# Residual stream parked in DRAM between the second norm and the output projection, and regrouped value-cache products in the sample attention

A Trainium2 kernel in Tile, reviewed for correctness before it was run.

## The reference

~~~python
import jax, jax.numpy as jnp
from jax import lax
import numpy as np
D_MODEL = 1024
BATCH = 1
SEQ = 512
DEPTH = 1
DEC_BATCH = 8
DEC_SEQ = 4
PAST_LEN = 2048
PAGE_SIZE = 128
MIX_WIDTH = D_MODEL
HEAD_DIM = 64
N_ATT_HEADS = (MIX_WIDTH // 2) // HEAD_DIM
ATT_WIDTH = N_ATT_HEADS * HEAD_DIM
N_ML_HEADS = 4
ML_WIDTH = MIX_WIDTH - ATT_WIDTH
ML_DK = ML_WIDTH // N_ML_HEADS
ML_DV = ML_DK
DILATED_PATTERNS = ((128, 1), (512, 4), (2048, 16))
MAX_WINDOW = 2048
ROPE_THETA = 10000.0
D_FF = 256 * ((8 * D_MODEL // 3 + 255) // 256)
ML_CHUNK = 128
NORM_EPS = 1e-6
IN_WIDTH = 3 * ATT_WIDTH + 4 * ML_WIDTH + 2 * N_ML_HEADS
kernel_name = "hymba_dilated_swa_mlstm_macaron_step"
def _rmsnorm(x, g):
    xf = x.astype(jnp.float32)
    y = xf * lax.rsqrt(jnp.mean(xf * xf, axis=-1, keepdims=True) + NORM_EPS)
    return (y * g.astype(jnp.float32)).astype(x.dtype)
def _rope(x, pos):
    half = HEAD_DIM // 2
    inv = ROPE_THETA ** (-jnp.arange(half, dtype=jnp.float32) / half)
    ang = pos.astype(jnp.float32)[:, None] * inv[None, :]
    cos = jnp.cos(ang)[None, :, None, :]
    sin = jnp.sin(ang)[None, :, None, :]
    xf = x.astype(jnp.float32)
    x1, x2 = xf[..., :half], xf[..., half:]
    return jnp.concatenate([x1 * cos - x2 * sin, x1 * sin + x2 * cos], axis=-1).astype(x.dtype)
def _swiglu(x, w_gate, w_up, w_down):
    return (jax.nn.silu(x @ w_gate) * (x @ w_up)) @ w_down
def _project(h, pos, w_in, q_gain, k_gain):
    B, T, _ = h.shape
    z = h @ w_in
    widths = (ATT_WIDTH,) * 3 + (ML_WIDTH,) * 4 + (N_ML_HEADS,) * 2
    idx = [sum(widths[:i + 1]) for i in range(len(widths) - 1)]
    aq, ak, av, mq, mk, mv, mo, mi, mf = jnp.split(z, idx, axis=-1)
    aq = _rope(_rmsnorm(aq.reshape(B, T, N_ATT_HEADS, HEAD_DIM), q_gain), pos)
    ak = _rope(_rmsnorm(ak.reshape(B, T, N_ATT_HEADS, HEAD_DIM), k_gain), pos)
    av = av.reshape(B, T, N_ATT_HEADS, HEAD_DIM)
    mq = mq.reshape(B, T, N_ML_HEADS, ML_DK)
    mk = mk.reshape(B, T, N_ML_HEADS, ML_DK) * (ML_DK ** -0.5)
    mv = mv.reshape(B, T, N_ML_HEADS, ML_DV)
    return aq, ak, av, mq, mk, mv, mo, mi, mf
def _merge_by_denominator(outs, lses):
    wts = jax.nn.softmax(jnp.stack(lses, 0), axis=0)
    return jnp.einsum('pbth,pbthd->bthd', wts, jnp.stack(outs, 0))
def _dilated_band_prompt(q, k, v, dil, n_back):
    B, S, H, Dh = q.shape
    L = S // dil
    nb = -(-L // n_back)
    Lp = nb * n_back
    def split(t):
        t = t.reshape(B, L, dil, H, Dh).transpose(0, 2, 1, 3, 4)
        t = jnp.pad(t, ((0, 0), (0, 0), (0, Lp - L), (0, 0), (0, 0)))
        return t.reshape(B, dil, nb, n_back, H, Dh)
    def with_prev(t):
        prev = jnp.pad(t[:, :, :-1], ((0, 0), (0, 0), (1, 0), (0, 0), (0, 0), (0, 0)))
        return jnp.concatenate([prev, t], axis=3)
    qb = split(q)
    kb = with_prev(split(k))
    vb = with_prev(split(v))
    s = jnp.einsum('brnqhd,brnkhd->brnhqk', qb, kb).astype(jnp.float32) * (HEAD_DIM ** -0.5)
    i = jnp.arange(n_back)[:, None]
    j = jnp.arange(2 * n_back)[None, :]
    band = (j >= i) & (j <= i + n_back)
    blk = jnp.arange(nb)[:, None, None]
    valid = band[None] & ((blk > 0) | (j[None] >= n_back))
    s = jnp.where(valid[None, None, :, None], s, -jnp.inf)
    m = jnp.max(s, axis=-1, keepdims=True)
    p = jnp.exp(s - m)
    den = jnp.sum(p, axis=-1, keepdims=True)
    o = jnp.einsum('brnhqk,brnkhd->brnqhd', p / den, vb.astype(jnp.float32))
    lse = (m + jnp.log(den))[..., 0]
    o = o.reshape(B, dil, Lp, H, Dh)[:, :, :L].transpose(0, 2, 1, 3, 4).reshape(B, S, H, Dh)
    lse = lse.transpose(0, 1, 2, 4, 3).reshape(B, dil, Lp, H)[:, :, :L]
    lse = lse.transpose(0, 2, 1, 3).reshape(B, S, H)
    return o, lse
def _dilated_attn_prompt(q, k, v):
    outs, lses = [], []
    for window, dil in DILATED_PATTERNS:
        o, l = _dilated_band_prompt(q, k, v, dil, window // dil)
        outs.append(o)
        lses.append(l)
    return _merge_by_denominator(outs, lses)
def _dilated_attn_sample(q, k_new, v_new, cache_k, cache_v):
    T = q.shape[1]
    Lb = cache_k.shape[1]
    kc = jnp.concatenate([cache_k, k_new.astype(cache_k.dtype)], axis=1)
    vc = jnp.concatenate([cache_v, v_new.astype(cache_v.dtype)], axis=1)
    t = jnp.arange(T)
    outs, lses = [], []
    for window, dil in DILATED_PATTERNS:
        n_back = window // dil
        j = jnp.arange(n_back + 1)
        rows = Lb + t[:, None] - dil * j[None, :]
        valid = rows >= 0
        rows = jnp.maximum(rows, 0)
        kg = kc[:, rows]
        vg = vc[:, rows]
        s = jnp.einsum('bthd,btjhd->bthj', q, kg).astype(jnp.float32) * (HEAD_DIM ** -0.5)
        s = jnp.where(valid[None, :, None, :], s, -jnp.inf)
        m = jnp.max(s, axis=-1, keepdims=True)
        p = jnp.exp(s - m)
        den = jnp.sum(p, axis=-1, keepdims=True)
        outs.append(jnp.einsum('bthj,btjhd->bthd', p / den, vg.astype(jnp.float32)))
        lses.append((m + jnp.log(den))[..., 0])
    return _merge_by_denominator(outs, lses)
def _mlstm_chunk(q, k, v, ig, lf, C, n, m):
    L = q.shape[1]
    b = jnp.cumsum(lf, axis=1).transpose(0, 2, 1)
    igt = ig.transpose(0, 2, 1)
    causal = jnp.tril(jnp.ones((L, L), dtype=bool))
    d = jnp.where(causal, b[..., :, None] - b[..., None, :] + igt[..., None, :], -jnp.inf)
    inter = b + m[..., None]
    m_t = jnp.maximum(jnp.max(d, axis=-1), inter)
    a = jnp.exp(d - m_t[..., None]) * jnp.einsum('bthk,bshk->bhts', q, k)
    w_inter = jnp.exp(inter - m_t)
    num = jnp.einsum('bhts,bshv->bthv', a, v) + jnp.einsum('bht,bthk,bhkv->bthv', w_inter, q, C)
    den = jnp.sum(a, axis=-1) + w_inter * jnp.einsum('bthk,bhk->bht', q, n)
    den = jnp.maximum(jnp.abs(den), jnp.exp(-m_t))
    h = num / den.transpose(0, 2, 1)[..., None]
    b_last = b[..., -1]
    g = b_last[..., None] - b + igt
    m_new = jnp.maximum(b_last + m, jnp.max(g, axis=-1))
    w_s = jnp.exp(g - m_new[..., None])
    w_c = jnp.exp(b_last + m - m_new)
    C_new = w_c[..., None, None] * C + jnp.einsum('bhs,bshk,bshv->bhkv', w_s, k, v)
    n_new = w_c[..., None] * n + jnp.einsum('bhs,bshk->bhk', w_s, k)
    return h, C_new, n_new, m_new
def _mlstm_prompt(q, k, v, ig, lf):
    B, S, H, Dk = q.shape
    ch = min(ML_CHUNK, S)
    nc = S // ch
    def to_chunks(a):
        return a.reshape((B, nc, ch) + a.shape[2:]).swapaxes(0, 1)
    C0 = jnp.zeros((B, H, Dk, ML_DV), jnp.float32)
    n0 = jnp.zeros((B, H, Dk), jnp.float32)
    m0 = jnp.zeros((B, H), jnp.float32)
    def step(carry, xs):
        C, n, m = carry
        h, C, n, m = _mlstm_chunk(*xs, C, n, m)
        return (C, n, m), h
    (C, n, m), hs = lax.scan(step, (C0, n0, m0), tuple(to_chunks(a) for a in (q, k, v, ig, lf)))
    return hs.swapaxes(0, 1).reshape(B, S, H, ML_DV), C, n, m
def _layer(x, pos, p, attn_cache, ml_state):
    B, T, _ = x.shape
    f32 = jnp.float32
    x = x + 0.5 * _swiglu(_rmsnorm(x, p['ffn1_norm']), p['ffn1_w_gate'], p['ffn1_w_up'], p['ffn1_w_down'])
    h = _rmsnorm(x, p['mix_norm'])
    aq, ak, av, mq, mk, mv, mo, mi, mf = _project(h, pos, p['w_in'], p['q_norm'], p['k_norm'])
    ig = mi.astype(f32) + p['b_igate'].astype(f32)
    lf = jax.nn.log_sigmoid(mf.astype(f32) + p['b_fgate'].astype(f32))
    mq, mk, mv = mq.astype(f32), mk.astype(f32), mv.astype(f32)
    if attn_cache is None:
        att = _dilated_attn_prompt(aq, ak, av)
        n_keep = min(MAX_WINDOW, T)
        att_state = (ak[:, T - n_keep:], av[:, T - n_keep:])
        hm, C, n, m = _mlstm_prompt(mq, mk, mv, ig, lf)
    else:
        att = _dilated_attn_sample(aq, ak, av, attn_cache[0], attn_cache[1])
        att_state = (ak, av)
        C0, n0, m0 = ml_state
        hm, C, n, m = _mlstm_chunk(mq, mk, mv, ig, lf, C0.astype(f32), n0.astype(f32), m0.astype(f32))
    hm = _rmsnorm(hm, p['ml_out_norm']) * jax.nn.sigmoid(mo.astype(f32)).reshape(B, T, N_ML_HEADS, ML_DV)
    mix = jnp.concatenate([att.reshape(B, T, ATT_WIDTH).astype(x.dtype),
                           hm.reshape(B, T, ML_WIDTH).astype(x.dtype)], axis=-1)
    x = x + mix @ p['w_out']
    x = x + 0.5 * _swiglu(_rmsnorm(x, p['ffn2_norm']), p['ffn2_w_gate'], p['ffn2_w_up'], p['ffn2_w_down'])
    return x, att_state, (C, n, m)
def setup_inputs(seed: int = 0) -> dict:
    key = jax.random.key(seed)
    ks = jax.random.split(key, 24)
    f32 = jnp.float32
    def nrm(k, shape, scale):
        return jax.random.normal(k, shape, f32) * scale
    def gain(k, shape):
        return 1.0 + 0.02 * jax.random.normal(k, shape, f32)
    win_buf = min(MAX_WINDOW, PAST_LEN)
    return {
        'x_prompt': nrm(ks[0], (BATCH, SEQ, D_MODEL), 1.0),
        'x_sample': nrm(ks[1], (DEC_BATCH, DEC_SEQ, D_MODEL), 1.0),
        'cache_k_win': nrm(ks[2], (DEPTH, DEC_BATCH, win_buf, N_ATT_HEADS, HEAD_DIM), 1.0),
        'cache_v_win': nrm(ks[3], (DEPTH, DEC_BATCH, win_buf, N_ATT_HEADS, HEAD_DIM), 1.0),
        'state_C': nrm(ks[4], (DEPTH, DEC_BATCH, N_ML_HEADS, ML_DK, ML_DV), 0.3),
        'state_n': nrm(ks[5], (DEPTH, DEC_BATCH, N_ML_HEADS, ML_DK), 0.3),
        'state_m': jax.random.uniform(ks[6], (DEPTH, DEC_BATCH, N_ML_HEADS), f32, 0.0, 4.0),
        'ffn1_norm': gain(ks[7], (DEPTH, D_MODEL)),
        'ffn1_w_gate': nrm(ks[8], (DEPTH, D_MODEL, D_FF), D_MODEL ** -0.5),
        'ffn1_w_up': nrm(ks[9], (DEPTH, D_MODEL, D_FF), D_MODEL ** -0.5),
        'ffn1_w_down': nrm(ks[10], (DEPTH, D_FF, D_MODEL), D_FF ** -0.5),
        'mix_norm': gain(ks[11], (DEPTH, D_MODEL)),
        'w_in': nrm(ks[12], (DEPTH, D_MODEL, IN_WIDTH), D_MODEL ** -0.5),
        'q_norm': gain(ks[13], (DEPTH, HEAD_DIM)),
        'k_norm': gain(ks[14], (DEPTH, HEAD_DIM)),
        'b_igate': nrm(ks[15], (DEPTH, N_ML_HEADS), 0.1),
        'b_fgate': jnp.linspace(3.0, 6.0, N_ML_HEADS, dtype=f32)[None, :] + nrm(ks[16], (DEPTH, N_ML_HEADS), 0.1),
        'ml_out_norm': gain(ks[17], (DEPTH, N_ML_HEADS, ML_DV)),
        'w_out': nrm(ks[18], (DEPTH, MIX_WIDTH, D_MODEL), MIX_WIDTH ** -0.5),
        'ffn2_norm': gain(ks[19], (DEPTH, D_MODEL)),
        'ffn2_w_gate': nrm(ks[20], (DEPTH, D_MODEL, D_FF), D_MODEL ** -0.5),
        'ffn2_w_up': nrm(ks[21], (DEPTH, D_MODEL, D_FF), D_MODEL ** -0.5),
        'ffn2_w_down': nrm(ks[22], (DEPTH, D_FF, D_MODEL), D_FF ** -0.5),
    }
def reference(x_prompt, x_sample, cache_k_win, cache_v_win, state_C, state_n, state_m,
              ffn1_norm, ffn1_w_gate, ffn1_w_up, ffn1_w_down, mix_norm, w_in, q_norm, k_norm,
              b_igate, b_fgate, ml_out_norm, w_out, ffn2_norm, ffn2_w_gate, ffn2_w_up, ffn2_w_down):
    pos_p = jnp.arange(x_prompt.shape[1], dtype=jnp.int32)
    pos_s = PAST_LEN + jnp.arange(x_sample.shape[1], dtype=jnp.int32)
    yp, ys = x_prompt, x_sample
    kp_l, vp_l, ks_l, vs_l = [], [], [], []
    Cp_l, np_l, mp_l, Cs_l, ns_l, ms_l = [], [], [], [], [], []
    for l in range(DEPTH):
        p = {
            'ffn1_norm': ffn1_norm[l], 'ffn1_w_gate': ffn1_w_gate[l], 'ffn1_w_up': ffn1_w_up[l],
            'ffn1_w_down': ffn1_w_down[l], 'mix_norm': mix_norm[l], 'w_in': w_in[l],
            'q_norm': q_norm[l], 'k_norm': k_norm[l], 'b_igate': b_igate[l], 'b_fgate': b_fgate[l],
            'ml_out_norm': ml_out_norm[l], 'w_out': w_out[l], 'ffn2_norm': ffn2_norm[l],
            'ffn2_w_gate': ffn2_w_gate[l], 'ffn2_w_up': ffn2_w_up[l], 'ffn2_w_down': ffn2_w_down[l],
        }
        yp, (kp, vp), (Cp, np_, mp) = _layer(yp, pos_p, p, None, None)
        ys, (ks, vs), (Cs, ns, ms) = _layer(ys, pos_s, p, (cache_k_win[l], cache_v_win[l]),
                                            (state_C[l], state_n[l], state_m[l]))
        kp_l.append(kp); vp_l.append(vp); ks_l.append(ks); vs_l.append(vs)
        Cp_l.append(Cp); np_l.append(np_); mp_l.append(mp)
        Cs_l.append(Cs); ns_l.append(ns); ms_l.append(ms)
    return (yp, ys, jnp.stack(kp_l), jnp.stack(vp_l), jnp.stack(ks_l), jnp.stack(vs_l),
            jnp.stack(Cp_l), jnp.stack(np_l), jnp.stack(mp_l),
            jnp.stack(Cs_l), jnp.stack(ns_l), jnp.stack(ms_l))
_drawn_inputs = setup_inputs
def setup_inputs(seed=0):
    import zlib
    import numpy as np
    out = dict(_drawn_inputs(seed))
    spreads = {}
    factors = {'ffn1_norm': 3.079,
     'q_norm': 26.935,
     'k_norm': 8.515,
     'b_igate': 8.0,
     'ml_out_norm': 25.181,
     'ffn2_norm': 7.66}
    for name, (base, spread) in spreads.items():
        noise = np.random.default_rng([zlib.crc32(name.encode()), seed]).standard_normal(out[name].shape)
        drawn = base * np.exp(spread * noise) if base else spread * noise
        out[name] = __import__('jax').numpy.asarray(drawn.astype(out[name].dtype))
    for name, factor in factors.items():
        out[name] = (out[name] * factor).astype(out[name].dtype)
    return out
~~~

## The kernel before

This version passed the check below.

Parts that the change does not touch are left out, as marked.

~~~python
from collections import deque
from contextlib import ExitStack
import concourse.bass as bass
import concourse.tile as tile
from concourse import mybir
from concourse._compat import with_exitstack
F32 = mybir.dt.float32
F32R = mybir.dt.float32r
AF = mybir.ActivationFunctionType
OP = mybir.AluOpType
AX = mybir.AxisListType
PSUM = bass.MemoryType.PSUM
DRAM = bass.MemoryType.DRAM
P = 128
D = 1024
S = 512
B = 8
T = 4
NS = B * T
N = S + NS
HN = N // 2
KD = D // P
FF = 2816
FP = FF // P // 2
PAST = 2048
NH = 8
HD = 64
ROW = NH * HD
NM = 4
EPS = 1e-6
NEG = -1.0e30
CH = S // P
FAR = 6
FN = FAR * 32
SW = FN + P + T
G = B * NH
V1 = P + 1
HB = B // 2
KS = float(P) ** -0.5
NT2 = 63
SPLIT_AHEAD = 2
SCORE_AHEAD = 1.5
ACC_POOL, SQ_POOL = 4, 6
SCORE_PRIO = 1
TABLES = {AF.Silu: 0, AF.Exp: 1, AF.Ln: 1, AF.Sigmoid: 2}
class Order:
    def __init__(self):
# ... lines 48 to 53 left out
        self.free = {"mm": [0.0] * 2, "aux": [0.0] * 4}
    def spawn(self, gen, prio=5, at=0.0, aux=0):
        self.threads.append([prio, len(self.threads), at, aux, None, gen])
        self.threads.sort(key=lambda h: h[0])
# ... lines 58 to 66 left out
    def runnable(self, h):
        if h[2] > self.t or (h[4] is not None and not h[4]()):
            return False
        return not h[3] or sum(f <= self.t for f in self.free["aux"]) >= h[3]
    def resume(self, h):
        self.take("aux", h[3])
# ... lines 73 to 77 left out
        y = y if isinstance(y, tuple) else (y, 0)
        h[2], h[3], h[4] = y[0], y[1], (y[2] if len(y) > 2 else None)
    def poll(self):
        again = True
# ... lines 82 to 93 left out
    def need(self, cond):
        while not cond():
            self.poll()
            if not cond():
                self.idle()
    def finish(self):
        self.poll()
        while self.threads:
            self.idle()
    def tensor_engine(self, at, cost):
        while self.busy and self.busy[0][1] < at - 3.4:
            self.busy.popleft()
        load = sum(b - max(a, at - 3.4) for a, b in self.busy)
        if load < 1.0:
            self.warm = False
        elif load > 3.0:
            self.warm = True
        end = at + cost * (1 if self.warm else 2)
        if self.busy and at - self.busy[-1][1] < 0.02:
            self.busy[-1][1] = end
        else:
            self.busy.append([at, end])
        return end, end
    def R(self, *aps):
# ... lines 118 to 120 left out
    def after(self, seen, aps, eng):
        t = 0.0
        for a in aps:
            end, by = seen.get(a.tensor.name, (0.0, eng))
            if by == eng == "dma" and seen is self.used:
                continue
            t = max(t, end + (0.0 if by == eng else 0.2))
        return t
    def issue(self, eng, cost, outs, ins):
        at = max(self.after(self.ready, ins, eng), self.after(self.used, outs, eng))
        if eng == "pe":
            self.t, end = self.tensor_engine(max(self.t, at), cost)
        elif eng == "dma":
            self.clock["hw"] = max(self.clock["hw"], at, self.t) + (0.65 if size(outs[0]) < 1024 else 0.47)
            end = self.clock[eng] = max(self.clock[eng], self.clock["hw"] + 0.65) + cost
            end += 0.77
        else:
            end = self.clock[eng] = max(self.clock[eng], at, self.t) + cost
        for a in outs:
            self.ready[a.tensor.name] = (end, eng)
# ... lines 141 to 148 left out
class Engine:
# ... lines 150 to 173 left out
    def __getattr__(self, op):
        fn = getattr(self.raw, op)
        def call(*args, **kw):
# ... lines 177 to 184 left out
            outs = [kw[k] for k in ("out", "accum_out") if k in kw]
            if "out" not in kw:
                outs.append(aps.pop(0))
            ins = aps + [v for k, v in kw.items() if isinstance(v, bass.AP) and k not in ("out", "accum_out")]
            c = self.cost(op, kw.get("out", args[0] if args else None), ins, kw)
            if op == "dma_start" and self.name == "pool":
# ... lines 191 to 197 left out
def hybrid_layer_kernel(ctx: ExitStack, tc: tile.TileContext, I: dict, C: dict, O: list):
    nc = tc.nc
    (y_prompt, y_sample, k_win_p, v_win_p, k_new_s, v_new_s, C_p, n_p, m_p, C_s, n_s, m_s) = O
    I = {k: (v[0] if v.shape[0] == 1 else v) for k, v in I.items()}
    gp = ctx.enter_context(tc.tile_pool(name="glob", bufs=1))
    wp = ctx.enter_context(tc.tile_pool(name="weights", bufs=1))
    pmm = ctx.enter_context(tc.tile_pool(name="pmm", bufs=2, space=PSUM))
    pax = ctx.enter_context(tc.tile_pool(name="pax", bufs=4, space=PSUM))
    dram = ctx.enter_context(tc.tile_pool(name="scratch", bufs=1, space=DRAM))
# ... lines 207 to 214 left out
    def aux():
        return pax.tile([P, 512], F32, name="aux", tag="aux")
# ... lines 217 to 221 left out
    def t2(name, shape=(P, N), dt=F32):
        return gp.tile(list(shape), dt, name=name, tag="t2", bufs=NT2)
    def small(name, shape, bufs=1):
        return gp.tile(list(shape), F32, name=name, tag=name, bufs=bufs)
# ... lines 226 to 240 left out
    gcol = small("gcol", (P, 32))
    grow1 = small("grow1", (KD, P))
    dma.dma_start(grow1, I["ffn1_norm"].rearrange("(m p) -> m p", p=P))
    onesd = small("onesd", (P, P))
    dve.memset(onesd, 1.0 / D)
    epsc = small("epsc", (P, 1))
    dve.memset(epsc, EPS)
    xT = [None] * KD
    class Norm:
        def __init__(self, g0):
            self.g0 = g0
            self.x = [None] * KD
            self.begun = self.n = 0
            self.rb = None
        def add(self, m):
            x = xT[m]
            yield R(x) - 0.3
            g = gcol[:, self.g0 + m:self.g0 + m + 1]
# ... lines 259 to 265 left out
            else:
                pool.tensor_tensor(sq, x, x, op=OP.mult)
            yield R(xh) - 0.3
            dve.scalar_tensor_tensor(xl, x, g, xh.bitcast(F32), op0=OP.mult, op1=OP.subtract)
            self.x[m] = (xh, xl)
            if first:
                self.acc = sq
            else:
                eng = pool if self.g0 == 0 and m < ACC_POOL else dve
                yield R(sq) - 0.3
                eng.tensor_tensor(self.acc, self.acc, sq, op=OP.add)
            self.n += 1
            if self.n == KD:
                od.spawn(self.finish(), 1, R(self.acc) - 0.2, 2)
        def finish(self):
            ms = aux(), aux()
            y, t = t2("rb"), t2("nt")
            for h in range(2):
                h_ = slice(h * HN, (h + 1) * HN)
                mm(ms[h][:, :HN], onesd, self.acc[:, h_])
                act.activation(t[:, h_], ms[h][:, :HN], AF.Ln, bias=epsc)
                act.activation(y[:, h_], t[:, h_], AF.Exp, scale=-0.5)
                act.activation(t[:, h_], y[:, h_], AF.Square)
            for h in range(2):
                h_ = slice(h * HN, (h + 1) * HN)
                dve.scalar_tensor_tensor(t[:, h_], ms[h][:, :HN], EPS, t[:, h_], op0=OP.add, op1=OP.mult)
                dve.tensor_scalar(t[:, h_], t[:, h_], -0.5, 1.5, op0=OP.mult, op1=OP.add)
                dve.tensor_tensor(y[:, h_], y[:, h_], t[:, h_], op=OP.mult)
            done(*ms)
            self.rb = y
            yield 0.0
        def xs(self, k):
            return self.x[k]
    def rsqrt(y, v, t):
        act.activation(t, v, AF.Ln)
        act.activation(y, t, AF.Exp, scale=-0.5)
        act.activation(t, y, AF.Square)
        yield R(t) - 0.3
        dve.tensor_tensor(t, t, v, op=OP.mult)
        dve.tensor_scalar(t, t, -0.5, 1.5, op0=OP.mult, op1=OP.add)
        dve.tensor_tensor(y, y, t, op=OP.mult)
    class Raw:
        def __init__(self, w, r0, nk, cols, *more):
            self.w, self.cols = w, cols
            self.parts = [(r0, nk)] + list(more)
            self.nk = sum(n for _, n in self.parts)
            self.left = len(cols)
            self.t = None
        def load(self):
            self.t = wp.tile([P, 8, 256], F32, name="wraw", tag="wraw", bufs=3)
            self.load_cols()
        def load_half(self, i):
            if i == 0:
                self.t = wp.tile([P, 8, 256], F32, name="wraw", tag="wraw", bufs=3)
            c = self.cols[i]
            dma.dma_start(self.t[:, :, i * P:(i + 1) * P], self.w[:, c:c + P].rearrange("(k p) c -> p k c", p=P))
        def load_cols(self):
            c0, n = self.cols[0], len(self.cols)
            together = all(c == c0 + i * P for i, c in enumerate(self.cols))
            k0 = 0
            for r0, nk in self.parts:
                rows = self.w[r0:r0 + nk * P]
                if together:
                    dma.dma_start(self.t[:, k0:k0 + nk, :n * P], rows[:, c0:c0 + n * P].rearrange("(k p) c -> p k c", p=P))
                else:
                    for i, c in enumerate(self.cols):
                        dma.dma_start(self.t[:, k0:k0 + nk, i * P:(i + 1) * P],
                                      rows[:, c:c + P].rearrange("(k p) c -> p k c", p=P))
                k0 += nk
    class Job:
        def __init__(self, raw, c, xs, after, start=True, stop=True, split=None):
            self.raw, self.c, self.xs, self.after = raw, c, xs, after
            self.start, self.stop, self.custom = start, stop, split
            self.nk = raw.nk if raw else KD
            self.w = None
        def split(self):
            hi = wp.tile([P, 8, P], F32R, name="whi", tag="wsp", bufs=6)
            lo = wp.tile([P, 8, P], F32R, name="wlo", tag="wsp", bufs=6)
            nk = self.nk
            if self.custom:
                self.custom(hi, lo)
            else:
                src = self.raw.t[:, :nk, self.c * P:(self.c + 1) * P]
                act.copy(hi[:, :nk], src)
                yield R(hi) - 0.3
                dve.tensor_tensor(lo[:, :nk], src, hi[:, :nk].bitcast(F32), op=OP.subtract)
                self.raw.left -= 1
            self.w = (hi, lo)
    def run(jobs):
        raws = []
        for j in jobs:
            if j.raw and j.raw not in raws:
                raws.append(j.raw)
        at = [0]
        def loader():
            for n, r in enumerate(raws):
                if n >= 3:
                    old = raws[n - 3]
                    yield 0, 0, lambda: old.left == 0
                    yield U(old.t)
                if r.t is None:
                    r.load()
            yield 0
        def splitter():
            for n, j in enumerate(jobs):
                yield 0, 0, lambda: at[0] >= n - SPLIT_AHEAD and (j.raw is None or j.raw.t is not None)
                if j.raw:
                    yield R(j.raw.t) - 0.3
                yield from j.split()
        od.spawn(loader(), 0)
        od.spawn(splitter(), 1)
        od.poll()
        def slot():
            od.need(lambda: od.avail("mm", 1))
            od.take("mm", 1)
            ps = pmm.tile([P, 2, 512], F32, name="mm", tag="mm")
            od.poll()
            return ps
        def products(j, ps, ks):
            od.need(lambda: j.w is not None)
            hi, lo = j.w
            for k in ks:
                od.need(lambda: j.xs(k) is not None)
                xh, xl = j.xs(k)
                for a, (w, x) in enumerate(((hi, xh), (hi, xl), (lo, xh))):
                    for h in range(2):
                        mm(ps[:, h, :HN], w[:, k, :], x[:, h * HN:(h + 1) * HN],
                           start=j.start and k == 0 and a == 0, stop=j.stop and k == j.nk - 1 and a == 2)
                od.poll()
        def finish(j, ps):
            if j.stop:
                od.spawn(j.after(ps[:, :, :HN], ps), 0)
                od.poll()
        first = [(j, slot()) for j in jobs[:2]]
        for ks in (range(0, 4), range(4, 8)):
            for i, (j, ps) in enumerate(first):
                products(j, ps, ks)
                if 7 in ks:
                    finish(j, ps)
                    at[0] = i + 1
        for i, j in enumerate(jobs[2:]):
            at[0] = i + 2
            if j.start:
                ps = slot()
            products(j, ps, range(j.nk))
            finish(j, ps)
    def ffn_jobs(pre, get_norm, after):
        wg, wu, wd = I[pre + "_w_gate"], I[pre + "_w_up"], I[pre + "_w_down"]
        jobs = []
        for part in range(2):
            f0 = part * FP
            hs = [None] * FP
            zg = [None] * FP
            def gate(f, zg=zg):
                def post(ps, full):
                    z = t2("zg")
                    yield 0, 0, lambda: get_norm().rb is not None
                    dve.tensor_tensor(halves(z), ps, halves(get_norm().rb), op=OP.mult)
                    done(full, kind="mm")
# ... lines 425 to 428 left out
            def up(f, zg=zg, hs=hs):
                def post(ps, full):
                    z = t2("zu")
                    yield 0, 0, lambda: zg[f] is not None
                    dve.tensor_tensor(halves(z), ps, halves(get_norm().rb), op=OP.mult)
                    done(full, kind="mm")
# ... lines 435 to 444 left out
            for f in range(0, FP, 2):
                n = min(2, FP - f)
                cols = [(f0 + f + i) * P for i in range(n)]
                rg, ru = Raw(wg, 0, 8, cols), Raw(wu, 0, 8, cols)
                jobs += [Job(rg, i, xs, gate(f + i)) for i in range(n)]
                jobs += [Job(ru, i, xs, up(f + i)) for i in range(n)]
            def down(m, part=part):
                def post(ps, full):
                    dve.scalar_tensor_tensor(halves(xT[m]), ps, 0.5, halves(xT[m]), op0=OP.mult, op1=OP.add)
                    done(full, kind="mm")
                    if part:
                        yield from after(m)
                    yield 0
                return post
            for m in range(0, KD, 2):
                cols = [m * P, (m + 1) * P]
                ra, rb_ = Raw(wd, f0 * P, 6, cols), Raw(wd, (f0 + 6) * P, 5, cols)
                for c in range(2):
                    jobs.append(Job(ra, c, lambda k, hs=hs: hs[k], None, True, False))
                    jobs.append(Job(rb_, c, lambda k, hs=hs: hs[6 + k], down(m + c), False, True))
        return jobs
    n1, n2, n3 = Norm(0), Norm(8), Norm(16)
    jobs = ffn_jobs("ffn1", lambda: n1, n2.add)
    xp4 = I["x_prompt"].rearrange("(b p) d -> p b d", p=P)
    xsm = I["x_sample"].flatten_outer_dims()
    xin = []
    for c in range(2):
# ... lines 472 to 478 left out
        xin.append((blocks, xs_))
        jobs[0].raw.load_half(c)
    jobs[2].raw.load()
    def start():
        yield R(grow1), 1
        pg_ = aux()
        tr(pg_[:, 0:KD], grow1, ident[0:KD, 0:KD])
        dve.tensor_copy(gcol[:, 0:KD], pg_[:, 0:KD])
        done(pg_)
        for c in range(2):
            blocks, xs_ = xin[c]
            for m in range(4):
# ... lines 491 to 498 left out
                copy(x[:, S:N], pb_[:, 0:NS])
                xT[4 * c + m] = x
                done(pa, pb_)
                od.spawn(n1.add(4 * c + m), 1)
        yield 0
    od.spawn(start(), 0)
    rb = lambda: n2.rb
    w_in, w_out = I["w_in"], I["w_out"]
    mxs = n2.xs
    def const(name, shape):
        t = small("c_" + name, shape)
# ... lines 510 to 512 left out
    ones64 = const("ones64", (P, P))
    graw = small("graw", (P, KD, 8))
    loads.append((graw, w_in[:, 3584:3592].rearrange("(k p) c -> p k c", p=P)))
    grow = small("grow", (32, P))
    pool.memset(grow, 0.0)
    for i, n in enumerate(("mix_norm", "ffn2_norm")):
        loads.append((grow[8 * i + 8:8 * i + 16], I[n].rearrange("(m p) -> m p", p=P)))
    loads.append((grow[24:28], I["ml_out_norm"]))
    for i, n in enumerate(("q_norm", "k_norm")):
        g = I[n]
        r_ = [grow[28 + 2 * i + a:29 + 2 * i + a].rearrange("o (e d) -> o e d", e=2) for a in range(2)]
# ... lines 524 to 533 left out
    tmask = const("tmask", (P, T))
    biasF = const("biasF", (P, FAR))
    biasN = const("biasN", (P, T))
    maskW = const("maskW", (G, T * T))
# ... lines 538 to 545 left out
    cols = small("cols", (P, CH + 1, 3, 32))
    sF, sN = small("sF", (P, FAR, G)), small("sN", (P, T, G))
    def constants_in():
        yield 60.0
# ... lines 550 to 555 left out
        tr(p[:, 0:32], grow, ident[0:32, 0:32])
        act.copy(gcol[:, KD:32], p[:, KD:32])
        done(p)
    od.spawn(constants_in(), 6)
    ev = set()
    def on(name):
# ... lines 562 to 572 left out
    def rope(dst, j, i, last):
        def post(ps, full):
            yield 0, 0, lambda: rb() is not None
            z, r, sq = t2("rz"), t2("rr"), t2("rs")
            dve.tensor_tensor(halves(z), ps, halves(rb()), op=OP.mult)
# ... lines 578 to 586 left out
            mss = aux(), aux()
            for h, ms in enumerate(mss):
                mm(ms[:, :HN], ones64, sq[:, h * HN:(h + 1) * HN])
                act.activation(v[:, h * HN:(h + 1) * HN], ms[:, :HN], AF.Identity, bias=epsc)
# ... lines 591 to 618 left out
    RH = ROW // 2
    for n_ in "qkv":
        scr[n_] = dram.tile([NS, ROW], F32, name=n_ + "_d")
# ... lines 622 to 639 left out
    def rows_done(tiles, name, dst_p, dst_s, keep):
# ... lines 641 to 658 left out
        return go
    def load_cache(c, b, i):
        t = t2("kv", (P, ROW))
        base = b * PAST * ROW
# ... lines 663 to 671 left out
    def scores(kind):
# ... lines 673 to 714 left out
        score_left[0] -= 1
        if not score_left[0]:
            ev.add("scores")
    def gate_split(hi, lo):
# ... lines 719 to 727 left out
    uw_d = dram.tile([2, NM, N], F32, name="uw_d")
    def gates(ps, full):
        yield 0, 0, lambda: rb() is not None
        r_ = rb()
        ig, x = row("ig"), row("fx")
# ... lines 733 to 839 left out
    def attention():
        for j in range(NH // 2):
            yield 0, 1, lambda: kT[j] is not None and qT[j] is not None and ("v", j // 2) in ev
            po = aux()
            att_left[j] = 2
            for e in range(2):
                od.spawn(attn_head(j, e, po), 2)
            yield 0, 0, lambda: att_left[j] == 0
            xh, xl = t2("mh", dt=F32R), t2("ml", dt=F32R)
# ... lines 849 to 854 left out
    def sample_att():
# ... lines 856 to 864 left out
        for grp in range(3):
            yield R(sF, sN), 1
            p = aux()
            tiles = range(4 * grp, min(4 * grp + 4, FAR + T))
            for i in tiles:
                tr(p[0:G, (i % 4) * P:(i % 4 + 1) * P], sF[:, i, :] if i < FAR else sN[:, i - FAR, :], ident)
            yield R(p) - 0.3
            for i in tiles:
                o = p[0:G, (i % 4) * P:(i % 4 + 1) * P]
                if i < FAR:
                    for t in range(T):
                        act.copy(sc[t][:, i * 32:(i + 1) * 32], o.rearrange("p (i t) -> p t i", t=T)[:, t])
                else:
                    act.copy(sc[i - FAR][:, FN:FN + P], o)
            done(p)
        snew = small("snew", (G, T, T))
# ... lines 881 to 886 left out
        yield R(*pws) - 0.3
        for i, pw in enumerate(pws):
            dve.tensor_reduce(snew[:, 2 * i:2 * i + 2], pw, axis=AX.X, op=OP.add)
        mx, dn = small("smx", (G, T)), small("sdn", (G, T))
# ... lines 891 to 906 left out
        for t0 in range(0, T, 2):
            pw = t2("pw2", (G, 2, HD, T))
            for t in range(2):
                pool.tensor_tensor(pw[:, t], bc(sc[t0 + t][:, FN + P:], 1, HD), vbh.rearrange("p u d -> p d u"),
                                   op=OP.mult)
            pws.append(pw)
        pb = [t2("pb", (P, 2, B, T, NH)) for _ in range(3)]
        pnr = t2("pnr", (P, B, T, NH))
        yield R(*scf), 2
        pf, pn_ = aux(), aux()
        for i in range(FAR):
            tr(pf[:, i * G:(i + 1) * G],
               scf[i // 3][:, (i % 3) * 32:(i % 3 + 1) * 32, :].rearrange("p i t -> p (i t)"), ident[0:G, 0:G])
        for t in range(T):
            tr(pn_[:, t * G:(t + 1) * G], sc[t][:, FN:FN + P], ident[0:G, 0:G])
        yield R(pn_) - 0.3
        act.copy(pnr, pn_[:, 0:T * G].rearrange("p (t b h) -> p b t h", t=T, b=B))
        for i in range(FAR):
            dve.tensor_tensor(pb[i // 2][:, i % 2],
                              bc(pf[:, i * G:(i + 1) * G].rearrange("p (b h) -> p b h", b=B), 2, T),
                              bc(bc(tmask, 1, B), 3, NH), op=OP.mult)
        done(pf, pn_)
        yield R(*pws) - 0.3
        onew = t2("onew", (G, T, HD))
        for i, pw in enumerate(pws):
            dve.tensor_reduce(onew[:, 2 * i:2 * i + 2], pw, axis=AX.X, op=OP.add)
        yield R(onew), 1
        pB = aux()
        for t in range(T):
            for e in range(2):
                idv = ident[0:G, 0:G].rearrange("p (g e) -> p g e", e=2)[:, :, e]
                mm(pB[HD * e:HD * e + HD, t * 32:(t + 1) * 32], onew[:, t, :], idv)
        attn = small("attn", (P, NH // 2, B, T))
        act.copy(attn, pB[:, 0:P].rearrange("p (t b j) -> p j b t", t=T, b=B))
        done(pB)
        seq = [(b, i) for b in range(B) for i in range(FAR + 1)]
        vts = {}
        def prefetch(n):
            for x in seq[n:n + 1]:
                vts[x] = load_cache(vc, *x)
        for n in range(3):
            prefetch(n)
        n = 0
        for g in range(2):
            yield 0, 1
            p = aux()
            for b4 in range(4):
                b = 4 * g + b4
                for i in range(FAR + 1):
                    prefetch(n + 3)
                    n += 1
                    yield R(vts[(b, i)], pnr, *pb)
                    w = pb[i // 2][:, i % 2, b] if i < FAR else pnr[:, b]
                    mm(p[32 * b4:32 * b4 + 32, :], w.rearrange("p t h -> p (t h)"), vts.pop((b, i)),
                       start=i == 0, stop=i == FAR, beside=b4 > 0, tile_position=(0, 32 * b4))
            pmk = t2("pmk", (P, NH, HD))
            dve.tensor_tensor(pmk, p.rearrange("p (h d) -> p h d", h=NH), bc(hmask, 2, HD), op=OP.mult)
            done(p)
            yield R(pmk), 1
            p2 = aux()
            for j in range(NH // 2):
                mm(p2[:, j * 16:(j + 1) * 16], pmk.rearrange("p h d -> p (h d)")[:, j * P:(j + 1) * P], sel)
            a = attn[:, :, 4 * g:4 * g + 4, :]
            dve.tensor_tensor(a, a, p2[:, 0:64].rearrange("p (j b t) -> p j b t", j=4, b=4), op=OP.add)
            done(p2)
        yield 0, 0, on("attention")
        for j in range(NH // 2):
            a = attn[:, j].rearrange("p b t -> p (b t)")
            xh, xl = samp_col[j]
            dve.tensor_copy(xh[:, S:N], a)
            dve.tensor_tensor(xl[:, S:N], a, xh[:, S:N].bitcast(F32), op=OP.subtract)
            mixed[j] = (xh, xl)
    H = [dict() for _ in range(NM)]
    def ml_k(h):
        def post(ps, full):
            yield 0, 0, lambda: rb() is not None
            k = H[h]["k"] = t2("mk")
            dve.scalar_tensor_tensor(halves(k), ps, KS, halves(rb()), op0=OP.mult, op1=OP.mult)
            done(full, kind="mm")
            yield R(k), 1, on("gates")
            p = aux()
            for c in range(CH):
                tr(p[:, c * P:(c + 1) * P], k[:, c * P:(c + 1) * P], ident)
            kw = t2("kw", (P, CH, P))
            dve.tensor_tensor(kw, p.rearrange("p (c d) -> p c d", c=CH), bc(cols[:, 0:CH, 1, h], 2, P), op=OP.mult)
            done(p)
            yield 0, 1
# ... lines 994 to 1000 left out
    def ml_v(h):
        def post(ps, full):
            yield 0, 0, lambda: rb() is not None
            vt = t2("mv")
            dve.tensor_tensor(halves(vt), ps, halves(rb()), op=OP.mult)
# ... lines 1006 to 1023 left out
    def ml_q(h):
        def post(ps, full):
            yield 0, 0, lambda: rb() is not None
            q = H[h]["q"] = t2("mq")
            dve.tensor_tensor(halves(q), ps, halves(rb()), op=OP.mult)
            done(full, kind="mm")
            od.spawn(ml_head(h), 2)
            yield 0
        return post
    def ml_o(h):
        def post(ps, full):
            yield 0, 0, lambda: rb() is not None
            z = H[h]["o"] = t2("mo")
            dve.tensor_tensor(halves(z), ps, halves(rb()), op=OP.mult)
            done(full, kind="mm")
            if h == NM - 1:
                od.spawn(ml_finish(), 2)
            yield 0
        return post
    def ml_head(h):
        d = H[h]
        yield 0, 0, on("gates")
        E, W = t2("E"), t2("W")
        dma.dma_start(E, sub(uw_d, h * N, [[0, P], [1, N]]))
        dma.dma_start(W, sub(uw_d, (NM + h) * N, [[0, P], [1, N]]))
        C0 = [t2("C0", (P, HB, V1)) for _ in range(2)]
        for i, c0 in enumerate(C0):
            dma.dma_start(c0[:, :, 0:P], I["state_C"][i * HB:(i + 1) * HB, h].rearrange("b k v -> k b v"))
        yield R(E, W) - 0.3, 0, lambda: "kws" in d and "vs" in d
# ... lines 1053 to 1058 left out
        pool.tensor_tensor(qw, q, W, op=OP.mult)
        for i, c0 in enumerate(C0):
            pool.tensor_copy(c0[:, :, P], n0[:, i * HB:(i + 1) * HB, h])
        yield R(E) - 0.3
# ... lines 1063 to 1116 left out
        for c0 in range(0, CH, 2):
            yield R(aT, qw, *Cs[1:]), 1
            po = aux()
            for e in range(2):
# ... lines 1121 to 1124 left out
                if c:
                    mm(o, qw[:, s_], Cs[c], start=False, stop=True)
            od.spawn(post(c0, 2, po, P, lambda c: hN[:, c, :]), 1)
        yield R(qm, aTs, *C0), 1
        po = aux()
        o = po[0:NS, 0:V1]
        mm(o, aTs, vs, start=True, stop=False)
        for b in range(B):
            mm(o, qm[:, b, :], C0[b // HB][:, b % HB, :], start=False, stop=b == B - 1)
        od.spawn(post(CH, 1, po, NS, lambda c: hS), 1)
        wc = W[:, S:N].rearrange("p (b t) -> p b t", t=T)[:, :, T - 1]
        vbs = []
        for i, c0 in enumerate(C0):
            vb = t2("vb", (NS, HB, V1))
            pool.tensor_tensor(vb, bc(vs, 1, HB), bc(bm32[:, i * HB:(i + 1) * HB], 2, V1), op=OP.mult)
            pool.tensor_tensor(c0, c0, bc(wc[:, i * HB:(i + 1) * HB], 2, V1), op=OP.mult)
            vbs.append(vb)
        yield od.t + 1.0, 0, lambda: len(posted) == 3
        yield R(ss) - 0.3
        rs, tt = small("rs", (P, CH + 1), 2), small("tt", (P, CH + 1), 2)
# ... lines 1145 to 1148 left out
        dve.tensor_scalar(hS, hS, rs[0:NS, CH:CH + 1], None, op0=OP.mult)
        for i, c0 in enumerate(C0):
            for b0 in range(0, HB, 2):
                yield R(vbs[i], c0) - 0.2, 1
# ... lines 1153 to 1184 left out
            dve.tensor_tensor(xl, hf, xh.bitcast(F32), op=OP.subtract)
            mixed[4 + h] = (xh, xl)
        yield 0, 1
        pn = aux()
        tr(pn[0:NM, 0:P], nP, ident)
        tr(pn[0:B * NM, P:2 * P], nS.rearrange("p b h -> p (b h)"), ident)
        nout = small("nout", (B * NM, 2, P))
        act.copy(nout[0:NM, 0, :], pn[0:NM, 0:P])
        act.copy(nout[:, 1, :], pn[0:B * NM, P:2 * P])
        done(pn)
        dma.dma_start(n_p[0, 0], nout[0:NM, 0, :])
        dma.dma_start(n_s[0].rearrange("b h d -> (b h) d"), nout[:, 1, :])
    k_done = rows_done(kT, "k", k_win_p, k_new_s, None)
    v_done = rows_done(vT, "v", v_win_p, v_new_s, vR)
    od.spawn(attention(), 2)
    od.spawn(sample_att(), 1)
    def pair_jobs(c0, afters):
        r = Raw(w_in, 0, 8, [c0, c0 + P])
        return [Job(r, i, mxs, a) for i, a in enumerate(afters)]
    def q_jobs(g):
        return pair_jobs(256 * g, [rope(qT, 2 * g + i, 0, q_done) for i in range(2)])
    def kv_jobs(g):
        return (pair_jobs(512 + 256 * g, [rope(kT, 2 * g + i, 1, k_done) for i in range(2)])
                + pair_jobs(1024 + 256 * g, [plain(vT, 2 * g + i, v_done) for i in range(2)]))
    def ml_jobs(h):
        r1 = Raw(w_in, 0, 8, [2048 + P * h, 2560 + P * h])
        r2 = Raw(w_in, 0, 8, [1536 + P * h, 3072 + P * h])
        return [Job(r1, 0, mxs, ml_k(h)), Job(r1, 1, mxs, ml_v(h)),
                Job(r2, 0, mxs, ml_q(h)), Job(r2, 1, mxs, ml_o(h))]
    jobs.append(Job(None, 0, mxs, gates, split=gate_split))
    jobs += q_jobs(0) + q_jobs(1) + kv_jobs(0) + ml_jobs(0) + kv_jobs(1)
    for h in range(1, NM):
        jobs += ml_jobs(h)
    def wo(m, last):
        def post(ps, full):
            x = xT[m]
            dve.tensor_tensor(halves(x), ps, halves(x), op=OP.add)
            done(full, kind="mm")
            if last:
                yield from n3.add(m)
            yield 0
        return post
    for m in range(0, KD, 2):
        r = Raw(w_out, 4 * P, 3, [m * P, (m + 1) * P])
        jobs += [Job(r, i, lambda k: mixed[4 + k], wo(m + i, False)) for i in range(2)]
    for m in range(0, KD, 2):
        r = Raw(w_out, 7 * P, 1, [m * P, (m + 1) * P], (0, 4))
        jobs += [Job(r, i, lambda k: mixed[(7, 0, 1, 2, 3)[k]], wo(m + i, True)) for i in range(2)]
    yp = y_prompt[0].rearrange("(b p) d -> p b d", p=P)
    ysm = y_sample.flatten_outer_dims()
    def store(m):
        yield R(xT[m]), 2
        pa, pb_ = aux(), aux()
        for b in range(CH):
            tr(pa[:, b * P:(b + 1) * P], xT[m][:, b * P:(b + 1) * P], ident)
        tr(pb_[0:NS, 0:P], xT[m][:, S:N], ident)
        yt, yst = t2("yt", (P, CH, P)), t2("yst", (NS, P))
        act.copy(yt.rearrange("p b d -> p (b d)"), pa)
        act.copy(yst, pb_[0:NS, 0:P])
        done(pa, pb_)
        yield R(yt) - 0.3
        dma.dma_start(yp[:, :, m * P:(m + 1) * P], yt)
        dma.dma_start(ysm[:, m * P:(m + 1) * P], yst)
    jobs += ffn_jobs("ffn2", lambda: n3, store)
    def late():
        yield 0, 0, lambda: n2.rb is not None
        yield from tables(0)
        yield from tables(1)
    od.spawn(late(), 4)
    run(jobs)
    od.finish()
def constants():
    import numpy as np
    f = np.float32
    c = {"ident": np.eye(P, dtype=f)}
    half = HD // 2
    inv = (10000.0 ** (-np.arange(half) / half)).astype(f)
    pos = np.concatenate([np.arange(S), PAST + np.tile(np.arange(T), B)]).astype(f)
    ang = (pos[None, :] * inv[:, None]).astype(f).astype(np.float64)
    cs, sn = np.cos(ang).astype(f), np.sin(ang).astype(f)
    c["cos"] = np.concatenate([cs, cs, cs, cs], 0)
    c["sin"] = np.concatenate([-sn, sn, -sn, sn], 0)
    c["ones64"] = np.kron(np.eye(2), np.full((HD, HD), 1.0 / HD)).astype(f)
    a = np.arange(P)
    c["caus"] = np.where(a[:, None] <= a[None, :], 0.0, NEG).astype(f)
    s = np.arange(NS)
    ok = (s[:, None] // T == s[None, :] // T) & (s[:, None] <= s[None, :])
    c["causS"] = np.where(ok, 0.0, NEG).astype(f)
    c["bmask"] = np.broadcast_to((s[None, :] // T == np.arange(B)[:, None]).astype(f).reshape(1, -1), (P, B * NS)).copy()
    c["bm32"] = (s[:, None] // T == np.arange(B)[None, :]).astype(f)
    def bias(d, n):
        return np.where(n > 0, 8.0 * np.log(np.maximum(n, 1)), NEG).astype(f)
    d = 128 * (3 - np.arange(4))[None, :, None] + a[:, None, None] - a[None, None, :]
    n = ((d <= 128).astype(int) + (d % 4 == 0) + (d % 16 == 0)) * (d >= 0)
    c["maskA"] = bias(d, n).reshape(P, S)
    c["hmask"] = (a[:, None] % NH == np.arange(NH)[None, :]).astype(f)
    c["sel"] = (a[:, None] // NH == np.arange(16)[None, :]).astype(f)
    c["tmask"] = (a[:, None] % T == np.arange(T)[None, :]).astype(f)
    i = a[:, None] // T + 32 * np.arange(3)[None, :]
    n2 = 1 + ((512 - 4 * i) % 16 == 0)
    c["biasF"] = np.concatenate([bias(i, n2), np.zeros((P, 3), f)], 1)
    t = np.arange(T)[None, :]
    d = 128 + t - a[:, None]
# ... lines 1288 to 1291 left out
_INS = ['x_prompt', 'x_sample', 'cache_k_win', 'cache_v_win', 'state_C', 'state_n', 'state_m', 'ffn1_norm',
        'ffn1_w_gate', 'ffn1_w_up', 'ffn1_w_down', 'mix_norm', 'w_in', 'q_norm', 'k_norm', 'b_igate', 'b_fgate',
        'ml_out_norm', 'w_out', 'ffn2_norm', 'ffn2_w_gate', 'ffn2_w_up', 'ffn2_w_down']
_OUTS = [((1, S, D), 'float32'), ((B, T, D), 'float32'),
# ... lines 1296 to 1299 left out
def kernel(**inputs):
    import numpy as _np
    import concourse.bacc as _bacc
    import concourse.tile as _tile
    from concourse import mybir as _mybir
    from concourse.bass_utils import run_bass_kernel_spmd as _run
    nc = _bacc.Bacc("TRN2", target_bir_lowering=False, num_devices=1)
    arrays, ins, consts, outs = {}, {}, {}, []
    for name in _INS:
        a = _np.ascontiguousarray(inputs[name])
        arrays[f"in_{name}_dram"] = a
        ins[name] = nc.dram_tensor(f"in_{name}_dram", a.shape, _mybir.dt.from_np(a.dtype), kind="ExternalInput").ap()
    for name, a in constants().items():
        arrays[f"in_c_{name}_dram"] = a
        consts[name] = nc.dram_tensor(f"in_c_{name}_dram", a.shape, _mybir.dt.from_np(a.dtype), kind="ExternalInput").ap()
    for i, (shape, dtype) in enumerate(_OUTS):
        dt = _mybir.dt.from_np(_np.dtype(dtype))
        outs.append(nc.dram_tensor(f"out_{i}_dram", shape, dt, kind="ExternalOutput").ap())
    with _tile.TileContext(nc) as tc:
        hybrid_layer_kernel(tc, ins, consts, outs)
    r = _run(nc, [arrays], core_ids=[0])
    return tuple(r.results[0][f"out_{i}_dram"] for i in range(len(_OUTS)))
~~~

## The change

The eight residual tiles `xT` sit idle from the mixer norm until the `w_out` jobs, so they are stored to a DRAM scratch `x_d` and loaded back just before the output projection. That leaves eight `t2` slots free while attention and the mLSTM heads run. The freed slots let the sample attention load the value cache four batches at a time. The four 32-column matmuls of one cache block are then issued side by side, on different column tiles of the array.

~~~diff
--- before.py
+++ after.py
@@ -295,8 +295,23 @@
             self.rb = y
             yield 0.0
         def xs(self, k):
             return self.x[k]
+    x_d = dram.tile([KD, P, N], F32, name="x_d")
+    def spill():
+        yield 0, 0, lambda: n2.n == KD
+        for m in range(KD):
+            yield R(xT[m]) - 0.3
+            dma.dma_start(x_d[m], xT[m])
+            xT[m] = None
+            yield od.t + 1.0
+    def reload():
+        yield 0, 0, lambda: at[0] >= first_out - 1
+        for m in range(KD):
+            x = t2("x")
+            dma.dma_start(x, x_d[m])
+            xT[m] = x
+            yield od.t + 1.0
     def rsqrt(y, v, t):
         act.activation(t, v, AF.Ln)
         act.activation(y, t, AF.Exp, scale=-0.5)
         act.activation(t, y, AF.Square)
@@ -350,14 +365,14 @@
                 yield R(hi) - 0.3
                 dve.tensor_tensor(lo[:, :nk], src, hi[:, :nk].bitcast(F32), op=OP.subtract)
                 self.raw.left -= 1
             self.w = (hi, lo)
+    at = [0]
     def run(jobs):
         raws = []
         for j in jobs:
             if j.raw and j.raw not in raws:
                 raws.append(j.raw)
-        at = [0]
         def loader():
             for n, r in enumerate(raws):
                 if n >= 3:
                     old = raws[n - 3]
@@ -938,27 +953,27 @@
                 mm(pB[HD * e:HD * e + HD, t * 32:(t + 1) * 32], onew[:, t, :], idv)
         attn = small("attn", (P, NH // 2, B, T))
         act.copy(attn, pB[:, 0:P].rearrange("p (t b j) -> p j b t", t=T, b=B))
         done(pB)
-        seq = [(b, i) for b in range(B) for i in range(FAR + 1)]
+        seq = [(g, i) for g in range(2) for i in range(FAR + 1)]
         vts = {}
         def prefetch(n):
-            for x in seq[n:n + 1]:
-                vts[x] = load_cache(vc, *x)
-        for n in range(3):
-            prefetch(n)
+            for g, i in seq[n:n + 1]:
+                vts[(g, i)] = [load_cache(vc, 4 * g + b4, i) for b4 in range(4)]
+        prefetch(0)
         n = 0
         for g in range(2):
             yield 0, 1
             p = aux()
-            for b4 in range(4):
-                b = 4 * g + b4
-                for i in range(FAR + 1):
-                    prefetch(n + 3)
-                    n += 1
-                    yield R(vts[(b, i)], pnr, *pb)
+            for i in range(FAR + 1):
+                prefetch(n + 1)
+                n += 1
+                quad = vts.pop((g, i))
+                yield R(*quad, pnr, *pb)
+                for b4, v in enumerate(quad):
+                    b = 4 * g + b4
                     w = pb[i // 2][:, i % 2, b] if i < FAR else pnr[:, b]
-                    mm(p[32 * b4:32 * b4 + 32, :], w.rearrange("p t h -> p (t h)"), vts.pop((b, i)),
+                    mm(p[32 * b4:32 * b4 + 32, :], w.rearrange("p t h -> p (t h)"), v,
                        start=i == 0, stop=i == FAR, beside=b4 > 0, tile_position=(0, 32 * b4))
             pmk = t2("pmk", (P, NH, HD))
             dve.tensor_tensor(pmk, p.rearrange("p (h d) -> p h d", h=NH), bc(hmask, 2, HD), op=OP.mult)
             done(p)
@@ -1214,10 +1229,12 @@
     jobs.append(Job(None, 0, mxs, gates, split=gate_split))
     jobs += q_jobs(0) + q_jobs(1) + kv_jobs(0) + ml_jobs(0) + kv_jobs(1)
     for h in range(1, NM):
         jobs += ml_jobs(h)
+    first_out = len(jobs)
     def wo(m, last):
         def post(ps, full):
+            yield 0, 0, lambda: xT[m] is not None
             x = xT[m]
             dve.tensor_tensor(halves(x), ps, halves(x), op=OP.add)
             done(full, kind="mm")
             if last:
@@ -1250,8 +1267,10 @@
         yield 0, 0, lambda: n2.rb is not None
         yield from tables(0)
         yield from tables(1)
     od.spawn(late(), 4)
+    od.spawn(spill(), 3)
+    od.spawn(reload(), 1)
     run(jobs)
     od.finish()
 def constants():
     import numpy as np
~~~

## The check

The check is the build for the chip, then a run in the instruction-level simulator with its race detector on. The run must end, and the outputs must be finite and agree with the reference within bounds. The ways it can end:

A. it passes
B. a data race: two accesses to the same memory (SBUF, PSUM or DRAM) that nothing orders, a PSUM bank conflict among them
C. a semaphore race: a wait that different increments can meet, or an increment or clear that is not ordered with a wait and can change what the wait sees
D. deadlock or hang: instructions wait on each other for ever, whether the build finds the cycle, the simulator stops, or the run times out
E. NaN or inf turns up in an output or on the way
F. wrong values: finite, but they differ from the reference by more than the check allows
G. a read of memory that was never written or still holds another tile's data, or an access out of bounds
H. the build refuses the kernel: no space, an operand or instruction that the hardware rules do not allow, or a check of the builder such as low-precision accumulation
I. the chip stops the program with an error

## The review, before the run

**Spill against the last readers of `xT`.** `spill` waits for `n2.n == KD`. `Norm.add` raises `self.n` only after its last read of `x`, the `scalar_tensor_tensor` into `xl`. The last users before it are the ffn1 `down` posts of `part` 1, which call `n2.add` after their write. Between spill and reload no visible code reads `xT`: mixer jobs read `n2.xs`, and `add` holds `x` in a local. The store is ordered behind the vector write as an ordinary tile dependency. Safe.

**Reload against spill through DRAM.** The Trainium skill, page "DMA: Bandwidth & Descriptors", says two DMAs on one queue are not ordered for write-then-read. `x_d` is a tile from the `dram` pool, like `uw_d`, so the dependency gets a semaphore. In trace order, `reload` needs `at[0] >= first_out - 1`. 28 projection jobs follow the gates job, against about eight 1 µs steps in `spill`. All 544 columns and 128 partitions are stored and loaded as F32, so the round trip is exact and nothing is unwritten.

**Index of the trigger.** `run` sets `at[0] = i + 2` over `jobs[2:]`, which is the true job index, so `first_out - 1` is `ml_o(3)`. Hoisting `at` is harmless because `run` is called once. `wo` waits on `xT[m] is not None`. If both `mm` slots are held by waiting posts, `od.need` idles forward and `reload` continues, so the trace cannot stick. `n3.add`, the ffn2 `down` and `store` all come after `wo`.

**The 63 `t2` slots (least trusted).** `Order` does not count this tag, and slots go in order of first write.
- Spilled window: minus 8 for `xT`. Value tiles rise from 4 live (`n` to `n+3`) to 8 (two quads), so the net is 4 fewer.
- If the next quad finds no slot, the current quad's matmuls need only `pb`, `pnr`, `p` and tiles already placed. They free 4.
- Across the change of `g`, quad (1,0) is held while `pmk` is allocated: 4 held tiles instead of 3.
- Reload window: eight `x` tiles may queue while the 16 `n2.x` tiles are live. Those are released by the `ml_o(3)` matmuls, which need weights and an `mm` bank but no new `t2` tile. The `mv` and `mq` posts that free the banks run in the `od.poll()` after their own jobs, before `at[0]` reaches the trigger. Sixteen slots therefore come back independently, against eight asked for.
- After that, occupancy exceeds the old version's by at most four value tiles, with the 16 `n2.x` slots gone.

The elided head code keeps this from being exact, but no cycle is found.

**Quad indexing.** `seq` has 14 entries. `prefetch(0)` precedes the loop and each trip prefetches `n + 1`. (1,0) is entry 7 and is loaded in trip 6. `prefetch(14)` is an empty slice. Every `pop((g, i))` finds its key, and `b = 4 * g + b4` matches both the load and the slice of `pb` or `pnr`.

**PSUM accumulation.** Four groups are now open at once in the single bank of `p`. Each writes 32 partitions at `32 * b4`, exactly one quadrant. The Trainium skill, page "PSUM — Partial Sum Buffer", says `first_mm` clears bits per bank and written quadrant, and that groups in different quadrants are independent. The `i == 0` start for `b4 = 1` therefore leaves quadrant 0's bits set. Each group keeps its seven products in the same order, so sums are unchanged. `pmk` reads `p` after all 56 matmuls of both value groups' layout for that `g` (28 per `g`) are issued, and one tile dependency covers it.

**Space and operands.** `x_d` is 2.2 MB of DRAM, with no new SBUF tag or wider slot. A `kv` tile is 512 columns, within 544. Matmul shapes, dtypes and `tile_position` are unchanged.

**Numerics.** There is no new arithmetic and no new NaN source.

Chances: A 0.75, B 0.03, C 0.01, D 0.11, E 0.01, F 0.04, G 0.02, H 0.03, I 0.00.

Forecast: A

## The result

The version passed the check. It also gave the right result on a Trainium2 chip.

## An earlier try

An earlier version of this change deadlocked:

~~~text
DeadlockException: Deadlock detected!
Tile kv_7720 (needed by I-7721, InstDMACopy from kernel.py::181) is waiting for a slot of tag 't2' of pool 'glob' (bufs=63); all of that tag's slots are held by C0_7339, C0_7340, W_7336, aT_7680, hf_6142, hf_7355, kv_7708, kv_7710, kv_7712, kv_7714, kv_7716, kv_7718, kw_7083, kw_7624, mh_5715, mh_6509, mh_7170, mk_7565, ml_5716, ml_6510, ml_7171, mo_5627, mo_6813, mo_7467, pS_7654, pb_7592, pb_7593, pb_7594, pnr_7595, qm_7684, qw_7484, rb_4284, rq_4847, rq_6093, vm_7200, vr_5080, vr_5105, vr_5128, vr_5153, x_143, x_153, x_163, x_173, x_183, x_213, x_223, x_244, xh_3653, xh_3735, xh_3822, xh_39 [cut]
If the tiles on a line above must be live at the same time, raise bufs= for their tag or give some of them another tag.
  line 1319, in kernel: with _tile.TileContext(nc) as tc:
~~~

From that version to this one:

~~~diff
--- before.py
+++ after.py
@@ -290,18 +290,33 @@
                 h_ = slice(h * HN, (h + 1) * HN)
                 dve.scalar_tensor_tensor(t[:, h_], ms[h][:, :HN], EPS, t[:, h_], op0=OP.add, op1=OP.mult)
                 dve.tensor_scalar(t[:, h_], t[:, h_], -0.5, 1.5, op0=OP.mult, op1=OP.add)
                 dve.tensor_tensor(y[:, h_], y[:, h_], t[:, h_], op=OP.mult)
             done(*ms)
             self.rb = y
             yield 0.0
         def xs(self, k):
             return self.x[k]
+    x_d = dram.tile([KD, P, N], F32, name="x_d")
+    def spill():
+        yield 0, 0, lambda: n2.n == KD
+        for m in range(KD):
+            yield R(xT[m]) - 0.3
+            dma.dma_start(x_d[m], xT[m])
+            xT[m] = None
+            yield od.t + 1.0
+    def reload():
+        yield 0, 0, lambda: at[0] >= first_out - 1
+        for m in range(KD):
+            x = t2("x")
+            dma.dma_start(x, x_d[m])
+            xT[m] = x
+            yield od.t + 1.0
     def rsqrt(y, v, t):
         act.activation(t, v, AF.Ln)
         act.activation(y, t, AF.Exp, scale=-0.5)
         act.activation(t, y, AF.Square)
         yield R(t) - 0.3
         dve.tensor_tensor(t, t, v, op=OP.mult)
         dve.tensor_scalar(t, t, -0.5, 1.5, op0=OP.mult, op1=OP.add)
         dve.tensor_tensor(y, y, t, op=OP.mult)
     class Raw:
@@ -345,24 +360,24 @@
             if self.custom:
                 self.custom(hi, lo)
             else:
                 src = self.raw.t[:, :nk, self.c * P:(self.c + 1) * P]
                 act.copy(hi[:, :nk], src)
                 yield R(hi) - 0.3
                 dve.tensor_tensor(lo[:, :nk], src, hi[:, :nk].bitcast(F32), op=OP.subtract)
                 self.raw.left -= 1
             self.w = (hi, lo)
+    at = [0]
     def run(jobs):
         raws = []
         for j in jobs:
             if j.raw and j.raw not in raws:
                 raws.append(j.raw)
-        at = [0]
         def loader():
             for n, r in enumerate(raws):
                 if n >= 3:
                     old = raws[n - 3]
                     yield 0, 0, lambda: old.left == 0
                     yield U(old.t)
                 if r.t is None:
                     r.load()
             yield 0
@@ -938,26 +953,25 @@
                 mm(pB[HD * e:HD * e + HD, t * 32:(t + 1) * 32], onew[:, t, :], idv)
         attn = small("attn", (P, NH // 2, B, T))
         act.copy(attn, pB[:, 0:P].rearrange("p (t b j) -> p j b t", t=T, b=B))
         done(pB)
         seq = [(g, i) for g in range(2) for i in range(FAR + 1)]
         vts = {}
         def prefetch(n):
             for g, i in seq[n:n + 1]:
                 vts[(g, i)] = [load_cache(vc, 4 * g + b4, i) for b4 in range(4)]
-        for n in range(2):
-            prefetch(n)
+        prefetch(0)
         n = 0
         for g in range(2):
             yield 0, 1
             p = aux()
             for i in range(FAR + 1):
-                prefetch(n + 2)
+                prefetch(n + 1)
                 n += 1
                 quad = vts.pop((g, i))
                 yield R(*quad, pnr, *pb)
                 for b4, v in enumerate(quad):
                     b = 4 * g + b4
                     w = pb[i // 2][:, i % 2, b] if i < FAR else pnr[:, b]
                     mm(p[32 * b4:32 * b4 + 32, :], w.rearrange("p t h -> p (t h)"), v,
                        start=i == 0, stop=i == FAR, beside=b4 > 0, tile_position=(0, 32 * b4))
             pmk = t2("pmk", (P, NH, HD))
@@ -1210,20 +1224,22 @@
     def ml_jobs(h):
         r1 = Raw(w_in, 0, 8, [2048 + P * h, 2560 + P * h])
         r2 = Raw(w_in, 0, 8, [1536 + P * h, 3072 + P * h])
         return [Job(r1, 0, mxs, ml_k(h)), Job(r1, 1, mxs, ml_v(h)),
                 Job(r2, 0, mxs, ml_q(h)), Job(r2, 1, mxs, ml_o(h))]
     jobs.append(Job(None, 0, mxs, gates, split=gate_split))
     jobs += q_jobs(0) + q_jobs(1) + kv_jobs(0) + ml_jobs(0) + kv_jobs(1)
     for h in range(1, NM):
         jobs += ml_jobs(h)
+    first_out = len(jobs)
     def wo(m, last):
         def post(ps, full):
+            yield 0, 0, lambda: xT[m] is not None
             x = xT[m]
             dve.tensor_tensor(halves(x), ps, halves(x), op=OP.add)
             done(full, kind="mm")
             if last:
                 yield from n3.add(m)
             yield 0
         return post
     for m in range(0, KD, 2):
         r = Raw(w_out, 4 * P, 3, [m * P, (m + 1) * P])
@@ -1246,18 +1262,20 @@
         yield R(yt) - 0.3
         dma.dma_start(yp[:, :, m * P:(m + 1) * P], yt)
         dma.dma_start(ysm[:, m * P:(m + 1) * P], yst)
     jobs += ffn_jobs("ffn2", lambda: n3, store)
     def late():
         yield 0, 0, lambda: n2.rb is not None
         yield from tables(0)
         yield from tables(1)
     od.spawn(late(), 4)
+    od.spawn(spill(), 3)
+    od.spawn(reload(), 1)
     run(jobs)
     od.finish()
 def constants():
     import numpy as np
     f = np.float32
     c = {"ident": np.eye(P, dtype=f)}
     half = HD // 2
     inv = (10000.0 ** (-np.arange(half) / half)).astype(f)
     pos = np.concatenate([np.arange(S), PAST + np.tile(np.arange(T), B)]).astype(f)
~~~

## Which parts matter

Each of these was run through the same check:

- the change without its part at lines 359 to 359 (from `at = [0]`) of the kernel before: was refused by the build ("AssertionError: nothing left to wait for /   line 425, in run: ps = slot() /   line 395, in slot: od.need(lambda: od.avail("mm", 1))")

## Why

**The `t2` slots decide it.** The earlier try is the evidence. It had no `spill` or `reload`, and it called `prefetch(0)` and `prefetch(1)` before the loop and `prefetch(n + 2)` inside it. The build stopped with all 63 slots held and `kv_7720` waiting.

The visible holders include exactly six `kv_` tiles, 7708 to 7718 in steps of two. The list is in name order, so none is hidden by the cut. If 7708 is the first value tile, they are quad (0,0) and half of quad (0,1), and the waiter is the seventh.

In code order the eight `x_` tiles (143 to 244) come first, then those six, then `kv_7720`, then the matmuls of quad (0,0). So `kv_7720` waits on tiles whose last readers stand after it. The `x_` tiles match the eight residuals in number and early position. Without a spill, their next use is in `wo`.

The final version changes two things here. After the store nothing uses the old tile (`xT[m] = None`, and `reload` fills a new one), which gives back eight slots for the mixer window. `prefetch(n + 1)` cuts the live value tiles at a trip's start from 12 to 8. On the count above, only two more value tiles are then needed before the first matmuls, against eight slots given back.

Relative to the kernel before, the sum is 8 fewer residuals and 4 more value tiles. The depth cut alone, on the same count, still asks for eight tiles before the first matmul and could stop at the same seventh tile. Neither edit alone was run.

**The trigger of `reload`.** It reads `at[0] >= first_out - 1`, and `run` must advance that same list. The run without the edit at line 359 keeps `at = [0]` inside `run`, so the outer list stays at 0 and `reload` never starts. The `wo` posts wait on `xT[m] is not None` and keep both `mm` slots. The next `ps = slot()` then finds "nothing left to wait for". This is a stop while the kernel is traced, not Tile's slot deadlock. It shows that the hoisted list is needed.

**Spill before reload.** Both transfers name `x_d[m]`, a pool tile, so Tile tracks write then read. Their trace order rests on `n2.n == KD` at one end and, before the other, on the gates job and 27 of the 28 projection jobs, since the trigger is met when the last one begins. No line in `reload` checks that `spill` has finished. A much earlier trigger could read `x_d` unwritten (not run).

**Residual readers.** `add` raises `self.n` after it traces its last read of `x`, and `wo` waits for the reloaded tile. Without that wait, a `wo` post that came early would take `None` (not run).

**Four open groups in `p`.** Each batch writes `p[32 * b4:32 * b4 + 32, :]`, a whole quadrant, so `start=i == 0` for one batch leaves the other three alone. Two batches in one quadrant could have cleared each other's bits (not run).

**Indices.** `seq` has 14 entries, `prefetch(14)` is empty, and each `pop((g, i))` follows its load, made before the loop for (0,0) and one trip earlier for the rest.

The evidence does not settle what held back the matmuls of quad (0,0) in the earlier try, nor how many slots stay free now.

## On a chip

The Trainium skill, page "PSUM — Partial Sum Buffer", says a mistake between accumulation groups that share a bank and a quadrant gives wrong numbers and no error, so on a chip it has to be caught by a comparison with a reference. The chip run gave the right result, which agrees with the quadrant rule on that page. One such run does not bound timing-dependent effects such as the round trip through `x_d`; that rests on Tile's dependency, as read in the code.

## The review in hindsight

The forecast was right, and the step that decided it was the slot balance: "minus 8 for `xT`" against value tiles that "rise from 4 live" to 8, "so the net is 4 fewer". The earlier try confirms that this was the place to distrust.

One supporting step is weaker than it reads: "the current quad's matmuls need only `pb`, `pnr`, `p` and tiles already placed. They free 4." In the earlier try, `pb` and `pnr` were held, and on the tile count the whole first quad was placed, yet the build still deadlocked. The step assumed that `p` and everything feeding those matmuls could always proceed. `p` takes one of four `aux` banks, shared with threads that themselves need `t2` slots. The margin carried the forecast; this escape route did not.

"Hoisting `at` is harmless" was true but understated, since the run without that edit shows the shared list is what lets `reload` start. The words "so the trace cannot stick" likewise hold only if the trigger is reached.

The phrase "all 56 matmuls" is a slip for one `g`: each has 7 trips of 4, the 28 that the same sentence goes on to give.

## What to carry to other kernels

When a change deepens prefetch from a shared tag, count the tiles that must be live before the first consumer is reached in code order, and compare that with the slots long-lived tiles really give back. Do not rely on a consumer freeing slots because its own inputs look placed; the earlier try deadlocked on that count. When a trace-time thread waits on a counter, check that it reads the same object the loop advances, because a local that shadows it can leave every later waiter with nothing to wake it.
